# A change to a kernel

A Trainium2 kernel in Tile for eight cores. Each change is traced through the code before it is run; then its result is given, and at the end why.

## The inputs

From the reference program:

~~~python
D_MODEL = 1024
BATCH = 1
SEQ = 256
DEPTH = 1
MIX_WIDTH = D_MODEL
HEAD_DIM = 64
ATTN_WIDTH = MIX_WIDTH // 2
N_ATTN_HEADS = ATTN_WIDTH // HEAD_DIM
CONV_WIDTH = MIX_WIDTH - ATTN_WIDTH
CONV_GROUPS = 8
CONV_KERNEL = 31
MOBA_BLOCK = 256
MOBA_TOPK = 3
Q_CHUNK = 32
N_BUCKETS = 32
MAX_DISTANCE = 1024
FFN_HIDDEN = 2816
FFN_CONV = 3
EPS = 1e-6
NEG = -1e30
kernel_name = "hymba_moba_conformer_convffn_adaln"
_drawn_inputs = setup_float32
def setup_float32(seed: int = 0) -> dict:
    key = jax.random.key(0)
    ks = jax.random.split(key, 20)
    D, F = D_MODEL, FFN_HIDDEN
    n_in = 3 * ATTN_WIDTH + 2 * CONV_WIDTH
    nrm = jax.random.normal
    f32 = jnp.float32
    return {
        "x": nrm(ks[0], (BATCH, SEQ, D), f32),
        "c": nrm(ks[1], (BATCH, D), f32),
        "rel_bias": 0.5 * nrm(ks[2], (N_ATTN_HEADS, N_BUCKETS), f32),
        "ada_w": 0.5 * D ** -0.5 * nrm(ks[3], (DEPTH, D, 6 * D), f32),
        "ada_b": 0.02 * nrm(ks[4], (DEPTH, 6 * D), f32),
        "norm1_g": 1.0 + 0.05 * nrm(ks[5], (DEPTH, D), f32),
        "w_in": D ** -0.5 * nrm(ks[6], (DEPTH, D, n_in), f32),
        "q_norm_g": 1.0 + 0.05 * nrm(ks[7], (DEPTH, HEAD_DIM), f32),
        "k_norm_g": 1.0 + 0.05 * nrm(ks[8], (DEPTH, HEAD_DIM), f32),
        "conv_dw_w": CONV_KERNEL ** -0.5 * nrm(ks[9], (DEPTH, CONV_KERNEL, CONV_WIDTH), f32),
        "conv_dw_b": 0.02 * nrm(ks[10], (DEPTH, CONV_WIDTH), f32),
        "conv_norm_g": 1.0 + 0.05 * nrm(ks[11], (DEPTH, CONV_WIDTH), f32),
        "conv_norm_b": 0.02 * nrm(ks[12], (DEPTH, CONV_WIDTH), f32),
        "w_out": MIX_WIDTH ** -0.5 * nrm(ks[13], (DEPTH, MIX_WIDTH, D), f32),
        "norm2_g": 1.0 + 0.05 * nrm(ks[14], (DEPTH, D), f32),
        "w_up": D ** -0.5 * nrm(ks[15], (DEPTH, D, 2 * F), f32),
        "ffn_dw_w": FFN_CONV ** -0.5 * nrm(ks[16], (DEPTH, FFN_CONV, 2 * F), f32),
        "ffn_dw_b": 0.02 * nrm(ks[17], (DEPTH, 2 * F), f32),
        "w_down": F ** -0.5 * nrm(ks[18], (DEPTH, F, D), f32),
    }
def setup_float32(seed=0):
    import zlib
    import numpy as np
    out = dict(_drawn_inputs(seed))
    spreads = {}
    factors = {'rel_bias': 2.933,
     'ada_b': 2.775,
     'norm1_g': 6.585,
     'q_norm_g': 8.0,
     'k_norm_g': 8.0,
     'conv_dw_b': 8.0,
     'conv_norm_g': 7.189,
     'conv_norm_b': 29.733,
     'norm2_g': 3.757,
     'ffn_dw_b': 8.0}
    for name, (base, spread) in spreads.items():
        noise = np.random.default_rng([zlib.crc32(name.encode()), seed]).standard_normal(out[name].shape)
        drawn = base * np.exp(spread * noise) if base else spread * noise
        out[name] = __import__('jax').numpy.asarray(drawn.astype(out[name].dtype))
    for name, factor in factors.items():
        out[name] = (out[name] * factor).astype(out[name].dtype)
    return out
def setup_inputs():
    return {k: jnp.asarray(v).astype(jnp.bfloat16) for k, v in setup_float32(0).items()}
~~~

## The kernel

This version passes the check below. Parts that the changes do not touch are left out, as marked.

~~~python
import numpy as np
import concourse.bass as bass
from concourse import mybir
AF = mybir.ActivationFunctionType
ALU = mybir.AluOpType
AX = mybir.AxisListType
BF = mybir.dt.bfloat16
FH = mybir.dt.float16
F32 = mybir.dt.float32
ALL8 = ("core_a", "core_b", "hbm")
BUCKET_STARTS = [0, 1, 2, 3, 4, 5, 6, 7, 8, 9, 10, 11, 12, 13, 14, 15, 16, 21, 27, 35, 46, 59, 77, 99, 128, 166, 216]
EPS = 1e-6
def input_shard_spec():
    return {
# ... lines 15 to 22 left out
        "w_down": (None, ALL8, None),
# ... lines 24 to 35 left out
def kernel(tc, ins, outs):
    nc = tc.nc
    out = outs[0]
    V, S, G, T, SP = nc.vector, nc.scalar, nc.gpsimd, nc.tensor, nc.sync
    pid = SP.partition_id()
    oh_dram = nc.inline_tensor(_onehot(), name="t5_onehot")
    rank_dram = nc.inline_tensor(np.repeat(np.eye(8, dtype=np.float32)[:, None, :], 128, axis=1), name="rank_onehot")
    eye_dram = nc.inline_tensor(_eye(), name="eye128")
    ET = mybir.EngineType
    with tc.sbuf_pool(name="sb", bufs=1) as sb, tc.psum_pool(name="ps", bufs=1) as pp, tc.tile_pool(name="dr", bufs=1, space=bass.MemoryType.DRAM) as dr:
        with tc.manual_schedule(engines={ET.PE, ET.Activation, ET.DVE, ET.Pool, ET.SP}):
            body(tc, ins, out, V, S, G, T, SP, pid, sb, pp, dr, oh_dram, rank_dram, eye_dram)
def body(tc, ins, out, V, S, G, T, SP, pid, sb, pp, dr, oh_dram, rank_dram, eye_dram):
    def st(shape, dt, name):
        return sb.tile(shape, dt, name=name)
    def mm(name):
        return pp.tile([128, 512], F32, name=name, tag="mm", bufs=6)
    def sm(name):
        return pp.tile([128, 512], F32, name=name, tag="sm", bufs=2)
    def after(inst, *earlier):
        for e in earlier:
            tc.add_manual_dep(inst.ins, e.ins.name, mybir.DependencyInfo(mybir.DependencyClass.Sync, mybir.DependencyReason.DATA), reason="order")
        return inst
    c_t = st([128, 1], BF, "c_t")
    ada = st([128, 6144], BF, "ada")
    x_t = st([128, 2, 1024], BF, "x_t")
    eyeb = st([128, 128], BF, "eyeb")
    win = st([128, 8, 5, 64], BF, "win")
    stg1 = st([56, 128], BF, "stg1")
    stgA = st([16, 128], BF, "stgA")
    stgB = st([128, 128], BF, "stgB")
    stg3 = st([4, 704], BF, "stg3")
    oh = st([33, 384], BF, "oh")
    relc = st([33, 1], BF, "relc")
    rk = st([128, 8], F32, "rk")
    xo = st([128, 2, 128], BF, "xo")
    wout = st([128, 8, 128], BF, "wout")
    wupf = st([128, 5664], BF, "wup")
    wup = wupf[:, 0:5632].rearrange("p (k j n) -> p k j n", k=8, j=2)
    wdn = st([128, 3, 1024], BF, "wdn")
    m1s = st([128, 16], F32, "m1s")
    m1r = st([128, 8, 16], F32, "m1r")
    m2s = st([128, 32], F32, "m2s")
    m2r = st([128, 8, 32], F32, "m2r")
    ys = st([128, 256], BF, "ys")
    yr = st([128, 8, 256], BF, "yr")
    zs = st([128, 256], BF, "zs")
    zr = st([128, 8, 256], BF, "zr")
    qs = st([128, 2], F32, "qs")
    qr = st([128, 8, 2], F32, "qr")
    CH = ((0, 128), (128, 64), (192, 64))
    ZC = ((0, 96), (96, 96), (192, 64))
    PT = ((0, 192), (192, 64))
    hs = [st([128, 8, n], BF, f"hs{i}") for i, (_, n) in enumerate(CH)]
    hr = [st([128, 8, n], BF, f"hr{i}") for i, (_, n) in enumerate(CH)]
    fs = [st([n, 128], BF, f"fs{i}") for i, (_, n) in enumerate(CH)]
    fr = [st([n, 8, 128], BF, f"fr{i}") for i, (_, n) in enumerate(CH)]
    onef = st([128, 256], FH, "onef")
    V.memset(onef[:], 1.0)
    V.memset(relc[32:33, :], -1e30)
    V.memset(stgA[0:1, 0:64], 0.0)
    V.memset(stgB[:], 0.0)
    SP.dma_start(out=ada[:, 0:1024], in_=ins["ada_w"][0, :, 0:1024])
    S.dma_start(out=c_t[:], in_=ins["c"][0].rearrange("(p o) -> p o", o=1))
    S.preload_act_table_set("natural_log_exp_and_others")
    SP.dma_start(out=ada[:, 1024:2048], in_=ins["ada_w"][0, :, 1024:2048])
    S.dma_start(out=x_t[:, 0, :], in_=ins["x"][0, 0:128, :])
    SP.dma_start(out=x_t[:, 1, :], in_=ins["x"][0, 128:256, :])
    wi = ins["w_in"][0].rearrange("(k p) (j n) -> p k j n", p=128, j=5)[:, :, :, bass.ds(pid * 64, 64)]
    S.dma_start(out=eyeb[:], in_=eye_dram[:])
    S.dma_start(out=stg1[0:48, :], in_=ins["ada_b"][0].rearrange("(r f) -> r f", f=128))
    SP.dma_start(out=win[:, :, 2, :], in_=wi[:, :, 1, :])
    G.dma_start(out=stg1[48:56, :], in_=ins["norm1_g"][0].rearrange("(r f) -> r f", f=128))
    G.dma_start(out=oh[:], in_=oh_dram[:])
    G.dma_start(out=relc[0:32, :], in_=ins["rel_bias"][0].rearrange("(p o) -> p o", o=1))
    G.dma_start(out=stgA[0:1, 64:128], in_=ins["conv_dw_w"][0, 0:1, :])
    G.dma_start(out=stgA[1:16, :].rearrange("s (two c) -> s two c", two=2), in_=ins["conv_dw_w"][0, 1:31, :].rearrange("(s two) c -> s two c", two=2))
    fpar = st([128, 6, 4], F32, "fpar")
    mhalf = st([128, 2], F32, "mhalf")
    G.memset(fpar[:], 0.0)
# ... lines 116 to 122 stand in the diff
    yn = st([128, 2, 128], BF, "yn")
    cw = st([128, 16, 128], FH, "cw")
    bd = st([128, 128], BF, "bd")
# ... lines 126 to 139 stand in the diff
    V.memset(yn[:, :, 64:128], 0.0)
    V.memset(cw[:, :, 0:64], 0.0)
    V.memset(ok1[:], 1.0 / 1024)
    V.memset(ainp[:, 0:32], 0.0)
# ... lines 144 to 155 stand in the diff
        replica_groups=[list(range(8))],
        shared_outs=[m1r[:], m2r[:], yr[:], zr[:], qr[:], *[t[:] for t in hr], *[t[:] for t in fr]],
        sems=14,
    ) as cc:
        sems = cc.sems
        def send(dst, src, i):
            n = cc.remote_dma_broadcast_einops(dst, src, remote_sem=sems[i], repeat="R p f -> S p R f")
            cc.wait_inc(sems[i], n, acquire=[dst])
        ce = st([128, 1], F32, "ce")
        cs = st([128, 1], FH, "cs")
        S.activation(ce[:], c_t[:], AF.Exp, scale=-1.0)
        V.tensor_scalar(out=ce[:], in0=ce[:], scalar1=1.0, scalar2=None, op0=ALU.add)
        V.reciprocal(ce[:], ce[:])
        V.tensor_tensor(out=cs[:], in0=c_t[:], in1=ce[:], op=ALU.mult)
        warm(14)
        psm = sm("psm")
        for i in range(16):
            T.matmul(psm[:, i:i + 1], lhsT=ada[:, i * 128:(i + 1) * 128], rhs=cs[:], start=True, stop=True)
        warm(6)
# ... lines 175 to 184 stand in the diff
        G.dma_start(out=stgB[4:5, 64:128], in_=ins["conv_norm_b"][:])
        ps4 = sm("ps4")
        T.matmul(ps4[:, 0:384], lhsT=relc[:, 0:1].broadcast_to([33, 128]), rhs=oh[:], start=True, stop=True)
        par = st([128, 56], F32, "par")
        hpA = st([128, 16], BF, "hpA")
        cenf = st([128, 128], FH, "cenf")
        cen = cenf[:, 64:128]
        G.memset(cenf[:, 0:64], 0.0)
        ps1 = sm("ps1")
        T.matmul(ps1[:, 64:80], lhsT=stgA[:], rhs=eyeb[0:16, 0:16], start=True, stop=True)
        T.matmul(ps1[:, 0:56], lhsT=stg1[:], rhs=eyeb[0:56, 0:56], start=True, stop=True)
        warm(10)
        sq = st([128, 2, 512], BF, "sq")
        sv = st([128, 2, 512], BF, "sv")
        ss = st([128, 2, 2], F32, "ss")
        rx = st([128, 2], F32, "rx")
        dgx = st([128, 2, 128], FH, "dgx")
        for a in range(2):
            S.activation(sq[:, a, :], x_t[:, a, 0:512], AF.Square, accum_out=ss[:, 0, a:a + 1])
            V.scalar_tensor_tensor(out=sv[:, a, :], in0=x_t[:, a, 512:1024], scalar=1.0, in1=x_t[:, a, 512:1024], op0=ALU.mult, op1=ALU.mult, accum_out=ss[:, 1, a:a + 1])
        tb = st([128, 384], BF, "tb")
        S.activation(tb[:], ps4[:, 0:384], AF.Copy)
        tdr = dr.tile([128 * 384], BF, name="tdr")
        SP.dma_start(out=tdr[:].rearrange("(p f) -> p f", f=384), in_=tb[:])
        V.tensor_tensor(out=rx[:], in0=ss[:, 0, :], in1=ss[:, 1, :], op=ALU.add)
        V.tensor_copy(par[:], ps1[:, 0:56])
        S.activation(rx[:], rx[:], AF.Ln, scale=1.0 / 1024, bias=epst[:])
        S.activation(rx[:], rx[:], AF.Exp, scale=-0.5)
# ... lines 213 to 236 stand in the diff
        SP.dma_start(out=stgB[5:13, :], in_=ins["norm2_g"][0].rearrange("(r f) -> r f", f=128))
        wo = ins["w_out"][0]
        SP.dma_start(out=wout[0:64, :, :], in_=wo[0:512, :].rearrange("(r p) n -> p r n", p=64))
        SP.dma_start(out=stg3[0:3, :].rearrange("k (j n) -> k j n", j=2), in_=ins["ffn_dw_w"][0].rearrange("k (j n) -> k j n", j=2)[:, :, bass.ds(pid * 352, 352)])
        SP.dma_start(out=stg3[3:4, :].rearrange("k (j n) -> k j n", j=2), in_=ins["ffn_dw_b"][:].rearrange("k (j n) -> k j n", j=2)[:, :, bass.ds(pid * 352, 352)])
        biasT = st([128, 256], BF, "biasT")
        SP.dma_start(out=biasT[:], in_=tdr[127:127 + 128 * 383].rearrange("(p f) -> p f", f=383)[:, 0:256])
        SP.dma_start(out=ada[:, 4096:6144], in_=ins["ada_w"][0, :, 4096:6144])
        SP.dma_start(out=wout[64:128, :, :], in_=wo[512:1024, :].rearrange("(r p) n -> p r n", p=64))
        SP.dma_start(out=rk[:], in_=rank_dram[bass.ds(pid, 1), :, :].rearrange("o p f -> p (o f)"))
        SP.dma_start(out=xo[:], in_=ins["x"][0].rearrange("(a p) d -> p a d", p=128)[:, :, bass.ds(pid * 128, 128)])
        wu = ins["w_up"][0].rearrange("(k p) (j n) -> p k j n", p=128, j=2)[:, :, :, bass.ds(pid * 352, 352)]
        SP.dma_start(out=wup[:, :, 1, :], in_=wu[:, :, 1, :])
        SP.dma_start(out=wup[:, :, 0, :], in_=wu[:, :, 0, :])
# ... lines 251 to 317 stand in the diff
        T.matmul(psT[:, 256:384], lhsT=oneb[:], rhs=dn[:, 1, :], start=False, stop=True)
        pT = st([128, 384], BF, "pT")
        crs = st([128, 256], F32, "crs")
        S.activation(csq[64:128, :], psC[64:128, 0:256], AF.Square, bias=cbb[64:128, :])
        S.activation(pT[:], psT[:, 0:384], AF.Exp)
        pv = sm("pv")
        T.matmul(pv[:, 0:256], lhsT=o64[:], rhs=csq[:], start=True, stop=True)
# ... lines 325 to 350 stand in the diff
        send(yr[64:128, :, :], ys[64:128, :], 2)
        MI = (128, 128, 96)
        psf = sm("psf")
        for j in range(2):
            for i in range(3):
                m = MI[i]
                T.matmul(psf[0:m, (j * 3 + i) * 4:(j * 3 + i + 1) * 4], lhsT=stg3[:, j * 352 + i * 128:j * 352 + i * 128 + m], rhs=eyeb[0:4, 0:4], start=True, stop=True)
        for i in range(3):
            S.activation(fpar[0:MI[i], i:6:3, :], psf[0:MI[i], 0:24].rearrange("p (j c) -> p j c", c=4)[:, i:6:3, :], AF.Copy)
# ... lines 360 to 373 stand in the diff
        gs = st([128, 1], F32, "gs")
        V.tensor_tensor(out=gsel[:], in0=mod[:, 16:48].rearrange("p (a b) -> p a b", a=4), in1=rk[:].rearrange("p (o b) -> p o b", o=1).broadcast_to([128, 4, 8]), op=ALU.mult)
        V.tensor_reduce(out=gown[:], in_=gsel[:], op=ALU.add, axis=AX.X)
        V.tensor_tensor(out=gs[:], in0=gown[:, 0:1], in1=gown[:, 2:3], op=ALU.mult)
        xoT = st([128, 256], F32, "xoT")
# ... lines 379 to 384 stand in the diff
        nB = st([128, 6], F32, "nB")
        V.memset(nB[:], 0.0)
        def shift(j):
            for i in range(3):
# ... lines 389 to 397 stand in the diff
            for r in range(8):
                T.matmul(psO[c][:, 0:n], lhsT=wout[:, r, :], rhs=yr[:, r, lo:lo + n], start=(r == 0), stop=(r == 7))
            V.scalar_tensor_tensor(out=zs[:, lo:lo + n], in0=psO[c][:, 0:n], scalar=gs[:], in1=xs[:, lo:lo + n], op0=ALU.mult, op1=ALU.add)
            send(zr[:, :, lo:lo + n], zs[:, lo:lo + n], (4, 10, 13)[c])
        for c, (lo, n) in enumerate(ZC):
            V.scalar_tensor_tensor(out=x2f[:, lo:lo + n], in0=psO[c][:, 0:n], scalar=gown[:, 0:1], in1=xoT[:, lo:lo + n], op0=ALU.mult, op1=ALU.add)
        x2h = st([128, 256], FH, "x2h")
        sq2 = st([128, 256], BF, "sq2")
# ... lines 406 to 434 stand in the diff
        psU, pd = {}, {}
        G3, U3 = [(1, i) for i in range(3)], [(0, i) for i in range(3)]
        order = [U3[0], G3[0], U3[1], G3[1], U3[2], G3[2]]
        ut = [[st([128, PT[a][1]], F32, f"ut{a}{i}") for i in range(6)] for a in range(2)]
        def up(a, j, i, lo=None, n=None):
            if (a, j, i) not in psU:
                psU[a, j, i] = mm(f"pu{a}{j}{i}")
            if lo is None:
                lo, n = PT[a]
            o = lo - PT[a][0]
            for k in range(8):
                w0 = k * 704 + j * 352 + i * 128
                T.matmul(psU[a, j, i][:, o:o + n], lhsT=wupf[:, w0:w0 + 128], rhs=zr[:, k, lo:lo + n], start=(k == 0), stop=(k == 7))
        def scale(a, j, i):
            m, jj = MI[i], j * 3 + i
            lo, n = PT[a]
            V.tensor_tensor(out=hb[0:m, jj, 2 + lo:2 + lo + n], in0=psU[a, j, i][0:m, 0:n], in1=rbc[0:m, lo:lo + n], op=ALU.mult)
        def conv3(a, j, i):
            m, jj = MI[i], j * 3 + i
            lo, n = PT[a]
            pc = (mm, sm)[j](f"pc{a}{jj}")
            for k in range(3):
                T.matmul(pc[:, 0:n], lhsT=fdg[0:m, jj, k, :], rhs=hb[0:m, jj, k + lo:k + lo + n], start=(k == 0), stop=(k == 2))
            if j == 1:
                S.activation(sg[a][i][0:m, :], pc[0:m, 0:n], AF.Silu, bias=bp[0:m, jj:jj + 1])
            else:
                V.scalar_tensor_tensor(out=hid[a][i][0:m, :], in0=pc[0:m, 0:n], scalar=bp[0:m, jj:jj + 1], in1=sg[a][i][0:m, :], op0=ALU.add, op1=ALU.mult)
        def tapu(a, i):
            m = MI[i]
            lo, n = PT[a]
            t = ut[a][i][0:m, :]
            if (a, i) in DVE_TAPS:
                S.activation(t, hb[0:m, i, 2 + lo:2 + lo + n], AF.Identity, scale=fpar[0:m, i, 2:3], bias=bp[0:m, i:i + 1])
                for k in (1, 0):
                    V.scalar_tensor_tensor(out=t, in0=hb[0:m, i, k + lo:k + lo + n], scalar=fpar[0:m, i, k:k + 1], in1=t, op0=ALU.mult, op1=ALU.add)
            elif (a, i) in POOL_TAPS:
                w = ut[a][i + 3][0:m, :]
                S.activation(t, hb[0:m, i, 2 + lo:2 + lo + n], AF.Identity, scale=fpar[0:m, i, 2:3], bias=bp[0:m, i:i + 1])
                for k in (1, 0):
                    G.tensor_scalar(out=w, in0=hb[0:m, i, k + lo:k + lo + n], scalar1=fpar[0:m, i, k:k + 1], scalar2=None, op0=ALU.mult)
                    G.tensor_tensor(out=t, in0=t, in1=w, op=ALU.add)
        def gate(a, i):
            m = MI[i]
            V.tensor_tensor(out=hid[a][i][0:m, :], in0=ut[a][i][0:m, :], in1=sg[a][i][0:m, :], op=ALU.mult)
        DORD = ((1,2,0),(1,2,0),(0,1,2))
        def down(c, q):
            i = DORD[c][q]
            m = MI[i]
            lo, n = CH[c]
            a = c // 2
            lo -= PT[a][0]
            for hf in range(2):
                if (c, hf) not in pd:
                    pd[c, hf] = (mm, mm, sm)[c](f"pd{c}{hf}")
                for s in range(4):
                    d = hf * 512 + s * 128
                    T.matmul(pd[c, hf][:, s * n:(s + 1) * n], lhsT=wdn[0:m, i, d:d + 128], rhs=hid[a][i][0:m, lo:lo + n], start=(q == 0 and s == 0), stop=(q == 2 and s == 3))
        def ship(c):
            n = CH[c][1]
            for hf in range(2):
                dst = hs[c][:, hf * 4:(hf + 1) * 4, :].rearrange("p s f -> p (s f)")
                if hf == (0, 0, 1)[c]:
                    S.activation(dst, pd[c, hf][:, 0:4 * n], AF.Copy)
                else:
# ... lines 499 to 506 stand in the diff
            up(0, j, i)
        pq = sm("pq")
        T.matmul(pq[:, 0:256], lhsT=onef[:, 0:128], rhs=dr2[:].rearrange("p a b -> p (a b)"), start=True, stop=True)
        S.activation(rbc[:], pq[:, 0:256], AF.Copy)
        for j, i in order[4:]:
            up(0, j, i)
        g, u = G3, U3
        def tail_u(a, i):
            if (a, i) in DVE_TAPS + POOL_TAPS:
                gate(a, i)
            else:
                conv3(a, 0, i)
        DVE_TAPS = ((0,2),)
        POOL_TAPS = ((0,0),)
        plan = (
            (scale, 0, *u[0]), (tapu, 0, 0), (scale, 0, *g[0]), (scale, 0, *g[1]), (scale, 0, *u[1]), (scale, 0, *g[2]), (scale, 0, *u[2]),
            (conv3, 0, *g[0]), (conv3, 0, *g[1]), (tail_u, 0, 1), (up, 1, *u[0]), (scale, 1, *u[0]), (up, 1, *g[0]), (scale, 1, *g[0]), (tapu, 0, 2),
            (conv3, 0, *g[2]), (up, 1, *u[1]), (up, 1, *g[1]), (scale, 1, *u[1]), (tail_u, 0, 2), (scale, 1, *g[1]), (up, 1, *u[2]), (up, 1, *g[2]),
            (tail_u, 0, 0), (scale, 1, *u[2]), (scale, 1, *g[2]),
            (down, 0, 0), (down, 0, 1), (conv3, 1, *g[0]), (tail_u, 1, 0), (down, 0, 2), (ship, 0), (conv3, 1, *g[1]), (tail_u, 1, 1),
            (down, 1, 0), (conv3, 1, *g[2]), (tail_u, 1, 2), (down, 1, 1), (down, 1, 2), (ship, 1),
            (down, 2, 0), (down, 2, 1), (down, 2, 2), (ship, 2),
        )
        for f, *args in plan:
            f(*args)
        for c, (lo, n) in enumerate(CH):
            pf = mm(f"pf{c}")
            T.matmul(pf[0:n, 0:128], lhsT=x2h[:, lo:lo + n], rhs=eyeb[:], start=True, stop=False)
            for r in range(8):
                T.matmul(pf[0:n, 0:128], lhsT=hr[c][:, r, :], rhs=dg2[:], start=False, stop=(r == 7))
            last = V.tensor_copy(fs[c][:], pf[0:n, 0:128])
            send(fr[c][:], fs[c][:], (8, 9, 12)[c])
        for a, (lo, n) in enumerate(CH):
            after(SP.dma_start(out=out[0, lo:lo + n, :], in_=fr[a][:].rearrange("p r f -> p (r f)")), last)
~~~

## The check

Each version is built for the chip and then run in the instruction-level simulator with its race detector on. The run must end, and the outputs must be finite and agree with the reference within bounds. A version can fail by a data race, a semaphore race, a deadlock, NaN or inf, wrong values, a read of memory that it has not written, or a refusal by the build. The simulator fills memory that was never written with NaN and refuses most reads of bytes that still belong to an earlier tile. Tile gives a tile its slot at its first write; tiles of one tag take their slots in the order in which the code first writes them, while other ready work may be reordered; a deadlock over slots is found when the kernel is built. The race detector takes semaphore waits and drains, with what follows from them, as order. Queue order serves between TensorE's matmuls and transposes, except in the row-tile case below; on another engine it does not order a compute instruction's write after an earlier compute instruction's read, whatever the distance. It also counts as data races, when nothing orders them, two engines on one PSUM bank and 32-partition quadrant, reads included; two matmuls from different row tiles of one tiling mode into one bank and quadrant; and two Pool instructions in which different Q7 cores both read or both write the same 16 partitions, the cores being counted from each operand's start partition. A wait on an engine's compute instruction covers its earlier compute instructions. Most reads of SBUF or PSUM bytes last written under another tensor's name are refused, padding included.

## Change 1, to the kernel above

~~~diff
--- before.py
+++ after.py
@@ -116,7 +116,6 @@
     G.memset(mhalf[:], -0.5)
     o64 = st([128, 128], BF, "o64")
     csq = st([128, 256], BF, "csq")
-    sqq = st([128, 256], BF, "sqq")
     qk = st([128, 2, 256], FH, "qk")
     cvb = st([128, 1], FH, "cvb")
     v_t = st([128, 2, 128], BF, "v_t")
@@ -126,14 +125,11 @@
     oneb = st([128, 128], BF, "oneb")
     ok1 = st([128, 1], BF, "ok1")
     epst = st([128, 1], F32, "epst")
-    lnb = st([128, 1], F32, "lnb")
-    lsc = st([128, 1], F32, "lsc")
     ainp = st([128, 288], FH, "ainp")
     V.memset(epst[:], EPS)
     V.memset(oneb[:], 1.0)
     V.memset(o64[:], 1.0 / 64)
     V.memset(csq[0:64, :], 0.0)
-    V.memset(sqq[64:128, :], 0.0)
     V.memset(qk[64:128, :, :], 0.0)
     V.memset(cvb[0:64, :], 0.0)
     V.memset(v_t[:, :, 64:128], 1.0)
@@ -144,12 +140,9 @@
     G.memset(wupf[:, 5632:5664], 0.0)
     V.memset(bd[:], 0.0)
     V.memset(bd[0:64, 0:64], 1.0 / 64)
-    V.memset(lnb[0:64, :], EPS)
-    V.memset(lnb[64:128, :], 1.0)
-    V.memset(lsc[0:64, :], -0.5)
-    V.memset(lsc[64:128, :], -1.0)
-    def warm(n, w=256):
-        p = mm("warm")
+    V.memset(bd[64:128, 64:128], 1.0 / 64)
+    def warm(n, w=256, p=None):
+        p = mm("warm") if p is None else p
         for _ in range(n):
             T.matmul(p[:, 0:w], lhsT=onef[:, 0:128], rhs=onef[:, 0:w], start=True, stop=True)
     with tc.collective(
@@ -175,10 +168,10 @@
         m1 = V.tensor_copy(m1s[:], psm[:, 0:16])
         send(m1r[:], m1s[:], 0)
         after(SP.dma_start(out=win[:, :, 3, :], in_=wi[:, :, 4, :]), m1)
-        SP.dma_start(out=win[:, :, 0, :], in_=wi[:, :, 0, :])
-        SP.dma_start(out=win[:, :, 1, :], in_=wi[:, :, 3, :])
+        SP.dma_start(out=win[:, :, 0, :], in_=wi[:, :, 3, :])
+        SP.dma_start(out=win[:, :, 1, :], in_=wi[:, :, 0, :])
         SP.dma_start(out=win[:, :, 4, :], in_=wi[:, :, 2, :])
-        G.dma_start(out=stgB[0:1, 0:64], in_=ins["q_norm_g"][:])
+        G.dma_start(out=stgB[0:1, 64:128], in_=ins["q_norm_g"][:])
         G.dma_start(out=stgB[1:2, 0:64], in_=ins["k_norm_g"][:])
         G.dma_start(out=stgB[2:3, 64:128], in_=ins["conv_dw_b"][:])
         G.dma_start(out=stgB[3:4, 64:128], in_=ins["conv_norm_g"][:])
@@ -213,24 +206,24 @@
         mod = st([128, 48], F32, "mod")
         s1 = st([128, 8], F32, "s1")
         V.tensor_reduce(out=mod[:, 0:16], in_=m1r[:].rearrange("p r c -> p c r"), op=ALU.add, axis=AX.X)
-        for a in range(2):
-            V.tensor_scalar(out=dgx[:, a, :], in0=eyeb[:], scalar1=rx[:, a:a + 1], scalar2=None, op0=ALU.mult)
-        V.tensor_tensor(out=mod[:, 0:16], in0=mod[:, 0:16], in1=par[:, 0:16], op=ALU.add)
-        V.scalar_tensor_tensor(out=s1[:], in0=mod[:, 8:16], scalar=1.0, in1=par[:, 48:56], op0=ALU.add, op1=ALU.mult)
-        V.tensor_copy(hpA[:], ps1[:, 64:80])
         for h in range(2):
             V.tensor_scalar(out=cen[h * 64:(h + 1) * 64, :], in0=eyeb[h * 64:(h + 1) * 64, h * 64:(h + 1) * 64], scalar1=-1.0 / 64, scalar2=None, op0=ALU.add)
-        V.tensor_copy(bd[64:128, 64:128], eyeb[64:128, 64:128])
+        V.tensor_tensor(out=mod[:, 0:16], in0=mod[:, 0:16], in1=par[:, 0:16], op=ALU.add)
+        V.tensor_copy(hpA[:], ps1[:, 64:80])
+        V.scalar_tensor_tensor(out=s1[:], in0=mod[:, 8:16], scalar=1.0, in1=par[:, 48:56], op0=ALU.add, op1=ALU.mult)
+        for a in range(2):
+            V.tensor_scalar(out=dgx[:, a, :], in0=eyeb[:], scalar1=rx[:, a:a + 1], scalar2=None, op0=ALU.mult)
         G.tensor_tensor(out=cw[:, :, 64:128], in0=cen.rearrange("p (o b) -> p o b", o=1).broadcast_to([128, 16, 64]), in1=hpA[:].rearrange("p (a o) -> p a o", o=1).broadcast_to([128, 16, 64]), op=ALU.mult)
         pst = [mm(f"pst{g}") for g in range(4)]
-        for k in range(8):
+        KO = (2, 0, 3, 1, 6, 4, 7, 5)
+        for k in KO:
             for a in range(2):
                 T.matmul(pst[k // 2][:, (k % 2) * 256 + a * 128:(k % 2) * 256 + (a + 1) * 128], lhsT=x_t[:, a, k * 128:(k + 1) * 128], rhs=dgx[:, a, :], start=True, stop=True)
         xn = st([128, 8, 256], FH, "xn")
-        for k in range(8):
+        for k in KO:
             src = pst[k // 2][:, (k % 2) * 256:(k % 2 + 1) * 256]
             if k // 2 % 2 == 0:
-                V.tensor_scalar(out=xn[:, k, :], in0=src, scalar1=s1[:, k:k + 1], scalar2=mod[:, k:k + 1], op0=ALU.mult, op1=ALU.add)
+                V.scalar_tensor_tensor(out=xn[:, k, :], in0=src, scalar=s1[:, k:k + 1], in1=mod[:, k:k + 1].broadcast_to([128, 256]), op0=ALU.mult, op1=ALU.add)
             else:
                 S.activation(xn[:, k, :], src, AF.Identity, scale=s1[:, k:k + 1], bias=mod[:, k:k + 1])
         SP.dma_start(out=ada[:, 2048:4096], in_=ins["ada_w"][0, :, 2048:4096])
@@ -251,67 +244,65 @@
         psK, psQ = mm("psK"), mm("psQ")
         def proj(ps, lo, ks):
             for k in ks:
-                T.matmul(ps[:, 0:256], lhsT=win[:, k, lo:lo + 2, :].rearrange("p a b -> p (a b)"), rhs=xn[:, k, :], start=(k == 0), stop=(k == 7))
+                T.matmul(ps[:, 0:256], lhsT=win[:, k, lo:lo + 2, :].rearrange("p a b -> p (a b)"), rhs=xn[:, k, :], start=(k == KO[0]), stop=(k == KO[7]))
         ke = st([128, 256], BF, "ke")
         rke = st([128, 256], F32, "rke")
-        rq = st([64, 256], F32, "rq")
-        e1 = st([128, 256], F32, "e1")
+        e1 = st([64, 256], F32, "e1")
         for k in range(0, 8, 2):
-            proj(psK, 2, range(k, k + 2))
-            warm(1, 128)
-        S.activation(e1[64:128, :], psK[64:128, 0:256], AF.Exp, scale=-1.0)
+            proj(psK, 2, KO[k:k + 2])
+            warm(1, 128, psQ)
+        S.activation(e1[:], psK[64:128, 0:256], AF.Exp, scale=-1.0)
         S.activation(ke[0:64, :], psK[0:64, 0:256], AF.Square)
-        V.tensor_scalar(out=ke[64:128, :], in0=e1[64:128, :], scalar1=1e30, scalar2=None, op0=ALU.min)
-        proj(psQ, 0, range(5))
-        pmK = sm("pmK")
-        T.matmul(pmK[:, 0:256], lhsT=bd[:], rhs=ke[:], start=True, stop=True)
-        S.activation(rke[:], pmK[:, 0:256], AF.Ln, bias=lnb[:])
-        proj(psQ, 0, range(5, 8))
-        S.activation(rke[:], rke[:], AF.Exp, scale=lsc[:])
-        S.activation(sqq[0:64, :], psQ[0:64, 0:256], AF.Square)
+        V.tensor_scalar(out=e1[:], in0=e1[:], scalar1=1e30, scalar2=1.0, op0=ALU.min, op1=ALU.add)
+        V.reciprocal(e1[:], e1[:])
+        proj(psQ, 0, KO)
+        S.activation(ke[64:128, :], psQ[64:128, 0:256], AF.Square)
+        V.tensor_tensor(out=ainp[64:128, 30:286], in0=psQ[0:64, 0:256], in1=e1[:], op=ALU.mult)
+        V.tensor_tensor(out=ainp[0:64, 31:287], in0=psQ[0:64, 0:256], in1=e1[:], op=ALU.mult)
+        psV, psS, psT, psC = mm("psV"), mm("psS"), mm("psT"), mm("psC")
+        for a in range(2):
+            for k in range(8):
+                T.matmul(psV[:, a * 64:(a + 1) * 64], lhsT=xn[:, k, a * 128:(a + 1) * 128], rhs=win[:, k, 4, :], start=(k == 0), stop=(k == 7))
         hpB = st([128, 13], F32, "hpB")
         ps2 = sm("ps2")
-        gq = st([64, 1], F32, "gq")
+        gq = st([128, 1], F32, "gq")
         cbb = st([128, 1], F32, "cbb")
-        psS, psT, psV = mm("psS"), mm("psT"), mm("psV")
         T.matmul(ps2[:, 0:13], lhsT=stgB[:], rhs=eyeb[:, 0:13], start=True, stop=True)
         V.tensor_copy(hpB[:], ps2[:, 0:13])
-        V.tensor_scalar(out=gq[:], in0=hpB[0:64, 0:1], scalar1=0.125, scalar2=None, op0=ALU.mult)
+        V.tensor_scalar(out=gq[64:128, :], in0=hpB[64:128, 0:1], scalar1=0.125, scalar2=None, op0=ALU.mult)
         V.tensor_copy(cvb[64:128, :], hpB[64:128, 2:3])
-        for a in range(2):
-            for k in range(8):
-                T.matmul(psV[:, a * 64:(a + 1) * 64], lhsT=xn[:, k, a * 128:(a + 1) * 128], rhs=win[:, k, 4, :], start=(k == 0), stop=(k == 7))
+        pm = sm("pm")
+        T.matmul(pm[:, 0:256], lhsT=bd[:], rhs=ke[:], start=True, stop=True)
+        S.activation(rke[:], pm[:, 0:256], AF.Ln, bias=epst[:])
+        S.activation(rke[:], rke[:], AF.Exp, scale=-0.5)
+        def mod2(js):
+            for i in js:
+                T.matmul(ps2[:, 32 + i:33 + i], lhsT=ada[:, 2048 + i * 128:2048 + (i + 1) * 128], rhs=cs[:], start=True, stop=True)
+        mod2(range(16))
+        V.scalar_tensor_tensor(out=qk[0:64, 0, :], in0=psK[0:64, 0:256], scalar=hpB[0:64, 1:2], in1=rke[0:64, :], op0=ALU.mult, op1=ALU.mult)
+        V.scalar_tensor_tensor(out=qk[0:64, 1, :], in0=psQ[64:128, 0:256], scalar=gq[64:128, :], in1=rke[64:128, :], op0=ALU.mult, op1=ALU.mult)
+        S.activation(v_t[:, :, 0:64], psV[:, 0:128].rearrange("p (a b) -> p a b", a=2), AF.Copy)
+        def conv(js):
+            for j in js:
+                T.matmul(psC[:, 0:256], lhsT=cw[:, j, :], rhs=ainp[:, 2 * j:2 * j + 256], start=(j == 0), stop=(j == 15))
+        conv(range(4))
+        T.matmul(ps2[:, 16:17], lhsT=cenf[:], rhs=cvb[:], start=True, stop=True)
+        V.tensor_copy(cbb[64:128, :], ps2[64:128, 16:17])
         T.matmul(psS[:, 0:128], lhsT=biasT[:, 0:128], rhs=eyeb[:], start=True, stop=False)
         T.matmul(psS[:, 128:256], lhsT=biasT[:, 128:256], rhs=eyeb[:], start=False, stop=False)
         T.matmul(psS[:, 256:384], lhsT=biasT[:, 0:128], rhs=eyeb[:], start=False, stop=False)
         T.matmul(psT[:, 0:256], lhsT=eyeb[:], rhs=biasT[:, 0:256], start=True, stop=False)
         T.matmul(psT[:, 256:384], lhsT=eyeb[:], rhs=biasT[:, 0:128], start=False, stop=False)
-        T.matmul(ps2[:, 16:17], lhsT=cenf[:], rhs=cvb[:], start=True, stop=True)
-        pmQ = sm("pmQ")
-        T.matmul(pmQ[:, 0:256], lhsT=o64[:], rhs=sqq[:], start=True, stop=True)
-        S.activation(rq[:], pmQ[0:64, 0:256], AF.Ln, bias=epst[0:64, :])
-        S.activation(rq[:], rq[:], AF.Exp, scale=-0.5)
-        V.tensor_tensor(out=ainp[64:128, 30:286], in0=psQ[64:128, 0:256], in1=rke[64:128, :], op=ALU.mult)
-        V.tensor_tensor(out=ainp[0:64, 31:287], in0=psQ[64:128, 0:256], in1=rke[64:128, :], op=ALU.mult)
-        V.scalar_tensor_tensor(out=qk[0:64, 0, :], in0=psK[0:64, 0:256], scalar=hpB[0:64, 1:2], in1=rke[0:64, :], op0=ALU.mult, op1=ALU.mult)
-        V.tensor_copy(cbb[64:128, :], ps2[64:128, 16:17])
-        V.scalar_tensor_tensor(out=qk[0:64, 1, :], in0=psQ[0:64, 0:256], scalar=gq[:], in1=rq[:], op0=ALU.mult, op1=ALU.mult)
-        S.activation(v_t[:, :, 0:64], psV[:, 0:128].rearrange("p (a b) -> p a b", a=2), AF.Copy)
-        psC = mm("psC")
-        def conv(js):
-            for j in js:
-                T.matmul(psC[:, 0:256], lhsT=cw[:, j, :], rhs=ainp[:, 2 * j:2 * j + 256], start=(j == 0), stop=(j == 15))
-        warm(2)
-        conv(range(8))
+        conv(range(4, 8))
         T.matmul(psS[:, 0:128], lhsT=qk[:, 1, 0:128], rhs=qk[:, 0, 0:128], start=False, stop=False)
         T.matmul(psS[:, 128:384], lhsT=qk[:, 1, 128:256], rhs=qk[:, 0, :], start=False, stop=True)
-        conv(range(8, 16))
         T.matmul(psT[:, 0:256], lhsT=qk[:, 0, 0:128], rhs=qk[:, 1, :], start=False, stop=False)
         T.matmul(psT[:, 256:384], lhsT=qk[:, 0, 128:256], rhs=qk[:, 1, 128:256], start=False, stop=False)
+        conv(range(8, 16))
         nm = st([128, 2], F32, "nm")
         dn = st([128, 2, 128], BF, "dn")
         V.tensor_reduce(out=nm[:, 0:1], in_=psS[:, 0:128], op=ALU.max, axis=AX.X, negate=True)
-        V.tensor_scalar(out=dn[:, 0, :], in0=eyeb[:], scalar1=nm[:, 0:1], scalar2=None, op0=ALU.mult)
+        G.tensor_scalar(out=dn[:, 0, :], in0=eyeb[:], scalar1=nm[:, 0:1], scalar2=None, op0=ALU.mult)
         V.tensor_reduce(out=nm[:, 1:2], in_=psS[:, 128:384], op=ALU.max, axis=AX.X, negate=True)
         V.tensor_scalar(out=dn[:, 1, :], in0=eyeb[:], scalar1=nm[:, 1:2], scalar2=None, op0=ALU.mult)
         T.matmul(psT[:, 0:256], lhsT=oneb[:], rhs=dn[:].rearrange("p a b -> p (a b)"), start=False, stop=False)
@@ -325,26 +316,21 @@
         S.activation(crs[64:128, :], pv[64:128, 0:256], AF.Ln, bias=epst[64:128, :])
         S.activation(crs[64:128, :], crs[64:128, :], AF.Exp, scale=-0.5)
         S.preload_act_table_set("silu_and_others")
-        psY, psL = mm("psY"), sm("psL")
-        psm2 = mm("psm2")
-        for i in range(16):
-            T.matmul(psm2[:, i:i + 1], lhsT=ada[:, 2048 + i * 128:2048 + (i + 1) * 128], rhs=cs[:], start=True, stop=True)
+        psY, psL = mm("psY"), mm("psL")
         T.matmul(psY[:, 0:65], lhsT=pT[:, 0:128], rhs=v_t[:, 0, 0:65], start=True, stop=True)
         T.matmul(psY[:, 65:130], lhsT=pT[:, 128:256], rhs=v_t[:, 0, 0:65], start=True, stop=False)
         T.matmul(psY[:, 65:130], lhsT=pT[:, 256:384], rhs=v_t[:, 1, 0:65], start=False, stop=True)
-        for i in range(16, 32):
-            T.matmul(psm2[:, i:i + 1], lhsT=ada[:, 2048 + i * 128:2048 + (i + 1) * 128], rhs=cs[:], start=True, stop=True)
+        mod2(range(16, 32))
         rl = st([128, 2], F32, "rl")
         V.reciprocal(rl[:], psY[:, 0:130].rearrange("p (a c) -> p a c", a=2)[:, :, 64])
-        for a in range(2):
-            V.tensor_scalar(out=yn[:, a, 0:64], in0=psY[:, a * 65:a * 65 + 64], scalar1=rl[:, a:a + 1], scalar2=None, op0=ALU.mult)
-        m2c = V.tensor_copy(m2s[:], psm2[:, 0:32])
+        V.tensor_tensor(out=yn[:, :, 0:64], in0=psY[:, 0:130].rearrange("p (a c) -> p a c", a=2)[:, :, 0:64], in1=rl[:].rearrange("p (a o) -> p a o", o=1).broadcast_to([128, 2, 64]), op=ALU.mult)
+        V.tensor_copy(m2s[:], ps2[:, 32:64])
         send(m2r[:], m2s[:], 3)
-        after(SP.dma_start(out=wdn[0:96, 2, :], in_=ins["w_down"][0, 256:352, :]), m2c)
         cz = st([128, 256], F32, "cz")
         V.scalar_tensor_tensor(out=cz[64:128, :], in0=psC[64:128, 0:256], scalar=cbb[64:128, :], in1=crs[64:128, :], op0=ALU.add, op1=ALU.mult)
         for a in range(2):
             T.matmul(psL[:, a * 128:(a + 1) * 128], lhsT=yn[:, a, :], rhs=eyeb[:], start=True, stop=True)
+        warm(8)
         V.tensor_copy(ys[0:64, :], psL[0:64, 0:256])
         send(yr[0:64, :, :], ys[0:64, :], 1)
         S.activation(ys[64:128, :], cz[64:128, :], AF.Silu, scale=hpB[64:128, 3:4], bias=hpB[64:128, 4:5])
@@ -360,14 +346,12 @@
         fdg = st([128, 6, 3, 128], BF, "fdg")
         for j in (3, 4, 5, 1, 2, 0):
             G.tensor_tensor(out=fdg[:, j, :, :], in0=eyeb[:].rearrange("p (o b) -> p o b", o=1).broadcast_to([128, 3, 128]), in1=fpar[:, j, 0:3].rearrange("p (a o) -> p a o", o=1).broadcast_to([128, 3, 128]), op=ALU.mult)
-        warm(8)
         psx = sm("psx")
         for a in range(2):
             T.matmul(psx[:, 128 + a * 128:128 + (a + 1) * 128], lhsT=xo[:, a, :], rhs=eyeb[:], start=True, stop=True)
         V.tensor_reduce(out=mod[:, 16:48], in_=m2r[:].rearrange("p r c -> p c r"), op=ALU.add, axis=AX.X)
         V.tensor_tensor(out=mod[:, 16:48], in0=mod[:, 16:48], in1=par[:, 16:48], op=ALU.add)
         sh2 = st([128, 8], FH, "sh2")
-        V.tensor_copy(sh2[:], mod[:, 24:32])
         V.scalar_tensor_tensor(out=mod[:, 32:40], in0=mod[:, 32:40], scalar=1.0, in1=hpB[:, 5:13], op0=ALU.add, op1=ALU.mult)
         gsel = st([128, 4, 8], F32, "gsel")
         gown = st([128, 4], F32, "gown")
@@ -379,6 +363,7 @@
         S.activation(xoT[:], psx[:, 128:384], AF.Copy)
         xs = st([128, 256], F32, "xs")
         V.tensor_scalar(out=xs[:], in0=xoT[:], scalar1=gown[:, 2:3], scalar2=None, op0=ALU.mult)
+        V.tensor_copy(sh2[:], mod[:, 24:32])
         dg2 = st([128, 128], FH, "dg2")
         V.tensor_scalar(out=dg2[:], in0=eyeb[:], scalar1=gown[:, 3:4], scalar2=None, op0=ALU.mult)
         psB = sm("psB")
@@ -389,9 +374,9 @@
                 m = MI[i]
                 for k in range(8):
                     T.matmul(psB[0:m, j * 3 + i:j * 3 + i + 1], lhsT=wup[:, k, j, i * 128:i * 128 + m], rhs=sh2[:, k:k + 1], start=(k == 0), stop=(k == 7))
-        warm(5)
+        warm(3)
         shift(0)
-        warm(3)
+        warm(1)
         psO = [mm(f"psO{c}") for c in range(3)]
         x2f = st([128, 256], F32, "x2f")
         for c, (lo, n) in enumerate(ZC):
@@ -406,29 +391,7 @@
         S.activation(sq2[:], x2f[:], AF.Square)
         V.tensor_copy(x2h[:], x2f[:])
         shift(1)
-        warm(7)
-        psr = sm("psr")
-        for a in range(2):
-            T.matmul(psr[:, a:a + 1], lhsT=sq2[:, a * 128:(a + 1) * 128], rhs=ok1[:], start=True, stop=True)
-        V.tensor_scalar(out=qs[:], in0=psr[:, 0:2], scalar1=EPS / 8, scalar2=None, op0=ALU.add)
-        send(qr[:], qs[:], 5)
-        for i in range(3):
-            V.tensor_scalar(out=nB[0:MI[i], i:6:3], in0=psB[0:MI[i], i:6:3], scalar1=-1.0, scalar2=None, op0=ALU.mult)
-        hb = st([128, 6, 258], BF, "hb")
-        for h in range(2):
-            V.tensor_copy(hb[:, :, h], nB[:])
-        wsum = st([128, 6], F32, "wsum")
-        bp = st([128, 6], F32, "bp")
-        V.tensor_reduce(out=wsum[:], in_=fpar[:, :, 0:3], op=ALU.add, axis=AX.X)
-        V.tensor_tensor(out=bp[:], in0=wsum[:], in1=nB[:], op=ALU.mult)
-        V.tensor_tensor(out=bp[:], in0=fpar[:, :, 3], in1=bp[:], op=ALU.subtract)
-        r2 = st([128, 2], F32, "r2")
-        dr2 = st([128, 2, 128], FH, "dr2")
-        r2r = V.tensor_reduce(out=r2[:], in_=qr[:].rearrange("p r c -> p c r"), op=ALU.add, axis=AX.X)
-        after(SP.dma_start(out=wdn[:, 0:2, :], in_=ins["w_down"][0, 0:256, :].rearrange("(k p) n -> p k n", p=128)), r2r)
-        G.tensor_tensor(out=r2[:], in0=r2[:], in1=mhalf[:], op=ALU.pow)
-        for a in range(2):
-            V.tensor_scalar(out=dr2[:, a, :], in0=eyeb[:], scalar1=r2[:, a:a + 1], scalar2=None, op0=ALU.mult)
+        warm(2)
         rbc = st([128, 256], F32, "rbc")
         hid = [[st([128, PT[a][1]], BF, f"hid{a}{i}") for i in range(3)] for a in range(2)]
         sg = [[st([128, PT[a][1]], BF, f"sg{a}{i}") for i in range(3)] for a in range(2)]
@@ -499,8 +462,31 @@
                     V.tensor_copy(dst, pd[c, hf][:, 0:4 * n])
             n = cc.remote_dma_broadcast_einops(hr[c][:], hs[c][:], remote_sem=sems[(6, 7, 11)[c]], rearrange="R P S F -> S P R F")
             cc.wait_inc(sems[(6, 7, 11)[c]], n, acquire=[hr[c][:]])
-        for j, i in order[:2]:
-            up(0, j, i, *ZC[0])
+        up(0, *order[0], *ZC[0])
+        psr = sm("psr")
+        for a in range(2):
+            T.matmul(psr[:, a:a + 1], lhsT=sq2[:, a * 128:(a + 1) * 128], rhs=ok1[:], start=True, stop=True)
+        V.tensor_scalar(out=qs[:], in0=psr[:, 0:2], scalar1=EPS / 8, scalar2=None, op0=ALU.add)
+        send(qr[:], qs[:], 5)
+        for i in range(3):
+            V.tensor_scalar(out=nB[0:MI[i], i:6:3], in0=psB[0:MI[i], i:6:3], scalar1=-1.0, scalar2=None, op0=ALU.mult)
+        hb = st([128, 6, 258], BF, "hb")
+        for h in range(2):
+            V.tensor_copy(hb[:, :, h], nB[:])
+        wsum = st([128, 6], F32, "wsum")
+        bp = st([128, 6], F32, "bp")
+        V.tensor_reduce(out=wsum[:], in_=fpar[:, :, 0:3], op=ALU.add, axis=AX.X)
+        V.tensor_tensor(out=bp[:], in0=wsum[:], in1=nB[:], op=ALU.mult)
+        V.tensor_tensor(out=bp[:], in0=fpar[:, :, 3], in1=bp[:], op=ALU.subtract)
+        r2 = st([128, 2], F32, "r2")
+        dr2 = st([128, 2, 128], FH, "dr2")
+        r2r = V.tensor_reduce(out=r2[:], in_=qr[:].rearrange("p r c -> p c r"), op=ALU.add, axis=AX.X)
+        after(SP.dma_start(out=wdn[0:96, 2, :], in_=ins["w_down"][0, 256:352, :]), r2r)
+        after(SP.dma_start(out=wdn[:, 0:2, :], in_=ins["w_down"][0, 0:256, :].rearrange("(k p) n -> p k n", p=128)), r2r)
+        G.tensor_tensor(out=r2[:], in0=r2[:], in1=mhalf[:], op=ALU.pow)
+        for a in range(2):
+            V.tensor_scalar(out=dr2[:, a, :], in0=eyeb[:], scalar1=r2[:, a:a + 1], scalar2=None, op0=ALU.mult)
+        up(0, *order[1], *ZC[0])
         for j, i in order[:2]:
             up(0, j, i, *ZC[1])
         for j, i in order[2:4]:
~~~

### Trace

1. Hunks in order.
 - `sqq` goes.
 - `lnb`, `lsc` go; `bd[64:128, 64:128]` becomes 1/64 by memset; `warm` gains `p`.
 - `win` slots 0 and 1 swap (conv value now in 0, q in 1); `q_norm_g` goes to `stgB[0:1, 64:128]`.
 - The `pst`/`xn` loops follow `KO`; the VectorE form of `xn` becomes `scalar_tensor_tensor`; small VectorE ops are reordered.
 - The projection and attention block is rewritten: `e1` has 64 partitions, `ke`/`pm`/`rke` serve both k and q, `gq` has 128 partitions, `psV`, `psC`, `psS`, `psT` are reordered, `mod2` writes `ps2[:, 32:64]`, `dn[:, 0, :]` moves to Pool.
 - `psL` moves from tag sm to mm; `psm2` goes; `yn` is written by one op; the `wdn` row-2 DMA loses `m2c`; `warm(8)` moves.
 - `sh2` moves down; warm counts shrink.
 - The `psr`/`qs`/`nB`/`hb`/`bp`/`r2`/`dr2` block moves after `up(0, *order[0], *ZC[0])`; both `wdn` DMAs follow `r2r`.

2. Removed and moved names. The remaining code has no reader of `sqq`, `lnb`, `lsc`, `rq`, `pmK`, `pmQ`, `psm2` or `m2c`; the one use of `m2c` is deleted with it. `hb` and `bp` are used inside `scale`, `conv3` and `tapu`, which run only from `plan`, after both assignments. `up` needs only `psU`, `wupf`, `zr`, `PT`, all bound earlier. No unbound name.

3. Do the swapped halves stay consistent? `proj(psQ, 0, KO)` takes slots 0 and 1: partitions 0-63 are the conv value, 64-127 are q. `psK` is still k and then gate. `ainp` takes `psQ[0:64]` times `e1`, which is the sigmoid of `psK[64:128]`. The old code multiplied the same two quantities. `qk[0:64, 1, :]` reads `psQ[64:128]` with `gq[64:128]`, from `hpB[64:128, 0:1]`, which is row 0 of `stgB` at columns 64-127, where `q_norm_g` now lands. k uses `hpB[0:64, 1:2]`, row 1 at columns 0-63. Consistent.

4. Norms. `ke[0:64]` is k squared and `ke[64:128]` is q squared; `bd` has 1/64 in both diagonal blocks and 0 elsewhere. `pm` therefore holds both means, and Ln with bias `epst`, then Exp at -0.5, gives both inverse roots. `e1` is min(exp, 1e30) + 1, then its reciprocal: finite, never divided by zero. The values agree.

5. Accumulation flags. `KO = (2, 0, 3, 1, 6, 4, 7, 5)` is a permutation of 0..7. `proj` starts at `KO[0]` = 2 and stops at `KO[7]` = 5. For `psK` the trips are (2,0), (3,1), (6,4), (7,5), so start falls on the first and stop on the last. Does `warm(1, 128, psQ)` leave garbage in `psQ`? It writes columns 0-127 with start and stop, all before `proj(psQ, 0, KO)`. That proj's first matmul has start=True and overwrites 0-255. The Trainium skill's PSUM page says such a matmul clears the bits of the whole bank and overwrites, so nothing remains.

6. Shared bank `ps2`: columns 0-12, 16 and 32-63 are all start=True, single-matmul results. Clearing bits keeps data, and nothing there accumulates. VectorE reads (`hpB`, `cbb`, `m2s`) alternate with TensorE writes in one bank. Is this a collision? Tile's bank tracker serialises same-bank pairs of two engines within one tensor. `mod2(range(16))` and `mod2(range(16, 32))` cover 32..63, all that `m2s` copies. `psS` and `psT` each start once, and later column ranges find clear bits and overwrite; `psC` runs j 0..15 in its own bank. Closed.

7. Slots of sm (two): `psm`, `ps4`, `ps1`, `ps2`, `pm`, `pv`, `psf`, `psx`, `psB`, `psr`, `pq`. `ps2` now lives until the `m2s` copy, past `pv`. Could `pv` wait on `ps2`, whose last writes follow `pv` on TensorE? `pm` is free after the Ln into `rke`, which comes before `pv`; slots come from a free pool, so `pv` takes that one. A strict rotation would hand `pv` the slot of `ps2` and lock, but the pool is described as free-slot allocation. `psf` comes after `m2s`. `psr` meets `psB` live and `psx` already read by `xoT`: two live. `pq` comes after `qs` and the `nB` reads.

8. Slots of mm (six). At `psQ` the four `pst` tiles have their `xn` reads earlier in code, and the warm tiles are done: at most six. Next `psV`, `psC`, `psS`, `psT` join `psK`, `psQ`: exactly six, the four taking slots freed by `xn`. `psY` and `psL` come after the `psK`, `psQ`, `psV` and `psS` reads; `warm(8)` follows with `psC` and `psL` possibly live. `psO` takes three. The six a=0 `psU` tiles are all first written before any `scale`; the `psO` reads into `x2f` and the last warm precede them. Six fit.

9. Operands. `scalar_tensor_tensor` for `xn` has one PSUM input (`src`), an SBUF scalar and an SBUF broadcast `in1`. `ainp` has `psQ` in PSUM and `e1` in SBUF. `qk` q has `psQ` in PSUM, with `gq` and `rke` both at partition 64. No instruction takes two PSUM tensor inputs, which the PSUM page warns would read the second as zeros. The `yn` op has `psY` as [128, 2, 64] and `rl` broadcast to the same shape. Writes go to SBUF, where the 4-byte PSUM write rule does not apply.

10. Pool. `G.tensor_scalar` reads `eyeb` and `nm[:, 0:1]` and writes `dn[:, 0, :]`, all SBUF, starting at partition 0, so cores keep their own 16 partitions. VectorE later writes `nm[:, 1:2]` and `dn[:, 1, :]`: other bytes. The matmul with `dn[:]` depends on both writers through Tile. No overlap.

11. Unwritten memory. `e1` is filled on all 64 partitions; `gq` and `cbb` are written and read at 64-127 only; `ke` is written in both halves before `pm`; `qk[64:128]` and `cvb[0:64]` keep their memsets. `ainp` columns read are 0..285: the memset gives 0..31, and the products start at 30 and 31 and run to 285 and 286. `hb` columns 0 and 1 are written before `conv3`. Nothing is left unwritten.

12. Waiting across cores. TensorE now runs `up(0, *order[0], *ZC[0])`, which needs `zr[:, :, 0:96]` from all cores, before `psr`. Could a core withhold `zr` until `qr` arrives? Each `send(zr...)` stands before `psr` and depends on `psO`, `gs` and `xs`, none on `qr`. VectorE waits for `qr` at `r2r`, after issuing `qs`; `up(0, *order[1], ...)` needs nothing from VectorE after `x2f`. Semaphore indices 0-13 keep one use each. The `wdn` DMAs behind `r2r` precede `down`, and `r2r` does not depend on them. No cycle.

13. Remaining order. `mod2(range(16))` before the conv needs `ada[:, 2048:4096]`, issued on SP with no dependency on later TensorE work. `sh2` is copied before `shift(0)`, and `mod[:, 24:32]` is not altered between the old and new places. `fdg` and `dg2` are untouched.

14. Weighing. No fault was found. The riskiest new access is `ps2`, held across `pv` in a two-slot tag; it closes with `S.activation(rke[:], pm[:, 0:256], AF.Ln, bias=epst[:])`, which frees the other slot before `pv`. The forecast is a pass, with slot allocation as the main remaining doubt.

Verdict before the run: it passes the check (chance of passing: 86 in 100).

### Result

The version passed the check.

## Why change 1 passed

A near version read memory that it had not written, or went out of bounds:

~~~text
concourse.bass_interp.WorkerFailure: Worker process crashed during simulation: 1 (exit code 1), 2 (exit code 1), 3 (exit code 1), 4 (exit code 1), 5 (exit code 1), 6 (exit code 1), 7 (exit code 1), 8 (exit code 1)
Worker 1 raised RuntimeError: Attempt to read data for psum tensor ps2_397 (id: 17) accessed memory that's potentially conflicting with
- ps4_254 (line 54, id: 4)
(The other workers' errors are in this exception's `raised`, and on stderr.)
~~~

From that version to this one:

~~~diff
--- before.py
+++ after.py
@@ -282,5 +282,4 @@
         V.scalar_tensor_tensor(out=qk[0:64, 0, :], in0=psK[0:64, 0:256], scalar=hpB[0:64, 1:2], in1=rke[0:64, :], op0=ALU.mult, op1=ALU.mult)
         V.scalar_tensor_tensor(out=qk[0:64, 1, :], in0=psQ[64:128, 0:256], scalar=gq[64:128, :], in1=rke[64:128, :], op0=ALU.mult, op1=ALU.mult)
-        V.tensor_copy(cbb[64:128, :], ps2[64:128, 16:17])
         S.activation(v_t[:, :, 0:64], psV[:, 0:128].rearrange("p (a b) -> p a b", a=2), AF.Copy)
         def conv(js):
@@ -289,4 +288,5 @@
         conv(range(4))
         T.matmul(ps2[:, 16:17], lhsT=cenf[:], rhs=cvb[:], start=True, stop=True)
+        V.tensor_copy(cbb[64:128, :], ps2[64:128, 16:17])
         T.matmul(psS[:, 0:128], lhsT=biasT[:, 0:128], rhs=eyeb[:], start=True, stop=False)
         T.matmul(psS[:, 128:256], lhsT=biasT[:, 128:256], rhs=eyeb[:], start=False, stop=False)
~~~

The riskiest place is the `cbb` copy out of `ps2[64:128, 16:17]`. Column 16 has one writer, `T.matmul(ps2[:, 16:17], lhsT=cenf[:], rhs=cvb[:], start=True, stop=True)`, and the change puts that matmul after `conv(range(4))`, later than the two `qk` products. In the passing version `V.tensor_copy(cbb[64:128, :], ps2[64:128, 16:17])` follows it, so the copy depends on the matmul and reads bytes written under the name `ps2`.

The near version differs only in having the copy before `v_t`, ahead of that matmul. Other `ps2` columns (0 to 12, and 32 to 47 from `mod2(range(16))`) were already written, so the tile had its slot, but column 16 had not been written as `ps2`. Tile gives a read no dependency on a writer that comes later in the code. The message names the refused read as being of `ps2` and says the bytes potentially conflict with `ps4`, which wrote `ps4[:, 0:384]`, column 16 included. That agrees with `ps2` taking the slot of `ps4`. The message prints no instruction, but the copy is the only line that differs between the two versions, and the other reads of `ps2`, into `hpB` and `m2s`, follow the writers of their columns in both, so the copy is the refused read.

The deciding rule, that most reads of SBUF or PSUM bytes last written under another tensor's name are refused, is the check's. On a chip the copy would probably take a stale value into `cbb`: not run.

The `psQ` warm-up also holds, because `start=(k == KO[0])` overwrites.

The trace in hindsight. The forecast was right. Step 6 comes nearest the deciding place but treats the `ps2` reads as a bank question; step 11, on unwritten memory, covers which partitions of `cbb` are written and never asks whether column 16 is written before the copy. The pass therefore rested on a place the trace did not test.

The list of sm tiles in step 7 is incomplete: the `pc` tiles of `conv3` with j = 1, from `(mm, sm)[j]`, and the `pd` tiles of `down` with c = 2, from `(mm, mm, sm)[c]`, carry that tag too, on lines that the change leaves alone. Step 7's doubt, slots of sm, is settled by the pass: `ps2` kept across `pv` did not deadlock. Step 7 took the choice of a free slot from the description of the pool, and the build agrees with it.

To carry over. When a matmul into one column of a shared PSUM tile is moved later, check that every copy of that column still follows it in the code; other columns already written under the tile's name do not cover it.
